# A change to a kernel

A Trainium2 kernel in Tile. Each change is traced through the code before it is run; then its result is given, and at the end why.

## The inputs

From the reference program:

~~~python
D_MODEL = 1024
BATCH = 1
SEQ = 1024
DEPTH = 1
HEAD_DIM = 64
MIX_WIDTH = D_MODEL
N_FOX_HEADS = MIX_WIDTH // (2 * HEAD_DIM)
N_SWA_HEADS = MIX_WIDTH // (2 * HEAD_DIM)
N_SWA_KV_HEADS = 2
SWA_GROUP = N_SWA_HEADS // N_SWA_KV_HEADS
WINDOW = 128
Q_BLOCK = 128
ROPE_THETA = 10000.0
N_MEM = 256
N_XATTN_HEADS = 4
XATTN_HEAD_DIM = D_MODEL // N_XATTN_HEADS
N_GROUPS = 4
EXPERTS_PER_GROUP = 8
N_EXPERTS = N_GROUPS * EXPERTS_PER_GROUP
TOP_K_IN_GROUP = 2
D_EXPERT = 512
ROW_BLOCK = 128
LN_EPS = 1e-5
FOX_W = N_FOX_HEADS * HEAD_DIM
SWA_Q_W = N_SWA_HEADS * HEAD_DIM
SWA_KV_W = N_SWA_KV_HEADS * HEAD_DIM
IN_SIZES = (FOX_W, FOX_W, FOX_W, N_FOX_HEADS, SWA_Q_W, SWA_KV_W, SWA_KV_W)
IN_PROJ_W = sum(IN_SIZES)
kernel_name = 'hybrid_fox_swa_sink_hmoe_deepnorm'
~~~

The reference program's inputs, by name, type and shape:

~~~text
x: float32 [1, 1024, 1024]
mem: float32 [1, 256, 1024]
positions: int32 [1, 1024]
w_in: float32 [1, 1024, 2312]
b_forget: float32 [1, 8]
sinks: float32 [1, 8]
w_mix_out: float32 [1, 1024, 1024]
ln_mix_g: float32 [1, 1024]
ln_mix_b: float32 [1, 1024]
w_xq: float32 [1, 1024, 1024]
w_xkv: float32 [1, 1024, 2048]
w_xout: float32 [1, 1024, 1024]
ln_x_g: float32 [1, 1024]
ln_x_b: float32 [1, 1024]
w_route_group: float32 [1, 1024, 4]
b_route_group: float32 [1, 4]
w_route_expert: float32 [1, 4, 1024, 8]
b_route_expert: float32 [1, 4, 8]
w_exp_gate: float32 [1, 32, 1024, 512]
w_exp_up: float32 [1, 32, 1024, 512]
w_exp_down: float32 [1, 32, 512, 1024]
ln_ffn_g: float32 [1, 1024]
ln_ffn_b: float32 [1, 1024]
~~~

## The kernel

This version passes the check below. Parts that the changes do not touch are left out, as marked.

~~~python
import math
from contextlib import ExitStack
import numpy as np
import concourse.bass as bass
import concourse.tile as tile
from concourse import mybir
from concourse._compat import with_exitstack
F32 = mybir.dt.float32
F32R = mybir.dt.float32r
BF16 = mybir.dt.bfloat16
I32 = mybir.dt.int32
U32 = mybir.dt.uint32
AF = mybir.ActivationFunctionType
OP = mybir.AluOpType
AX = mybir.AxisListType
P = 128
T = 1024
NT = T // P
D = 1024
ND = D // P
NEXP = 32
DE = 512
NEG = -1.0e30
ALPHA = 2.0 ** 0.25
EPS = 1e-5
SLOTS = 46
WSLOTS = 31
CAPE = 1024
FAR = 1 << 20
def f(ap):
    return ap.bitcast(F32)
def MANUAL(tc):
    return None
@with_exitstack
def layer(ctx, tc, xT, x, memT, pos, wqk, wv, wf, wsq, wskv, b_forget, sinks, w_out, g1, b1,
          wxkv, wxqT, wxo, g2, b2, wr, br, wgu, wd, g3, b3, invf, out, dbg=None):
    nc = tc.nc
    consts = ctx.enter_context(tc.tile_pool(name="consts", bufs=1))
    sm = ctx.enter_context(tc.tile_pool(name="small", bufs=2))
    ps = ctx.enter_context(tc.tile_pool(name="ps", bufs=1, space=bass.MemoryType.PSUM))
    dr = ctx.enter_context(tc.tile_pool(name="dr", bufs=1, space=bass.MemoryType.DRAM))
    pools = ExitStack()
    s4p = pools.enter_context(tc.tile_pool(name="s4", bufs=SLOTS))
# ... lines 44 to 46 left out
    def s4(name, shape=(P, 1024), dt=F32):
        return s4p.tile(list(shape), dt, tag="s4", name=name)
    def pw1(name, shape=(P, 512), dt=F32):
        return ps.tile(list(shape), dt, tag="w", name=name, bufs=4)
    def pS(name, shape=(P, 1024)):
        return ps.tile(list(shape), F32, tag="S", name=name, bufs=2)
    pav = pw1
    mm = nc.tensor.matmul
    def split(raw, hi, lo):
        nc.scalar.activation(hi, raw, AF.Copy)
        nc.vector.tensor_sub(lo, raw, f(hi))
    def mm3(o, ah, al, bh, bl, st, sp):
        mm(o, ah, bh, start=st, stop=False, skip_group_check=True)
        mm(o, ah, bl, start=False, stop=False, skip_group_check=True)
        mm(o, al, bh, start=False, stop=sp, skip_group_check=True)
    class Stream:
        def __init__(self, name, srcs, shape, ahead=2):
            self.name, self.srcs, self.shape, self.ahead = name, srcs, list(shape), ahead
            self.raw, self.hl = {}, {}
            self.nl = self.ns = 0
        def load(self, n):
            while self.nl < min(n, len(self.srcs)):
                r = s4(self.name + "r", self.shape)
                nc.sync.dma_start(r, self.srcs[self.nl])
                self.raw[self.nl] = r
                self.nl += 1
        def split(self, n):
            self.load(n)
            while self.ns < min(n, len(self.srcs)):
                hi, lo = s4(self.name + "h", self.shape, F32R), s4(self.name + "l", self.shape, F32R)
                split(self.raw.pop(self.ns), hi, lo)
                self.hl[self.ns] = (hi, lo)
                self.ns += 1
        def get(self, i, pre=1):
            self.split(i + 1)
            self.load(i + 1 + self.ahead)
            self.split(i + 1 + pre)
            return self.hl.pop(i)
    def weave(main, fill):
        for want in main:
            got = 0.0
            while got < want:
                c = next(fill, None)
                if c is None:
                    break
                got += c
    def drain(g):
        for _ in g:
            pass
    def bcast(name, src, pool=None, n=D):
        v_ = s4(name, (P, n)) if pool is None else pool.tile([P, n], F32, name=name)
        nc.gpsimd.dma_start(v_, bass.AP(tensor=src.tensor, offset=src.offset, ap=[[0, P], [1, n]]))
        return v_
    oT_d = dr.tile([NT, P, ND, P], F32, name="oT_d")
    h1_d = dr.tile([T, D], F32, name="h1_d")
    h2_d = dr.tile([T, D], F32, name="h2_d")
    c_d = dr.tile([8, T], F32, name="c_d")
    xr, kvr = [], []
    wf_sb = consts.tile([P, ND, 32], F32, name="wf_sb")
# ... lines 106 to 115 left out
    bf_sb = consts.tile([8, 1], F32, name="bf_sb")
    nc.gpsimd.dma_start(bf_sb, b_forget)
    jp = consts.tile([P, P], I32, name="jp")
    nc.gpsimd.iota(jp, pattern=[[1, P]], base=0, channel_multiplier=-1)
    identF = consts.tile([P, P], F32, name="identF")
    nc.vector.tensor_scalar(identF, jp, 0.0, None, op0=OP.is_equal)
    identR = consts.tile([P, P], F32R, name="identR")
    nc.vector.tensor_copy(identR, identF)
    identB = consts.tile([P, P], BF16, name="identB")
    nc.vector.tensor_copy(identB, identF)
    low = consts.tile([P, P], BF16, name="low")
    nc.vector.tensor_scalar(low, jp, 0.0, None, op0=OP.is_gt)
    onesB = consts.tile([P, P], BF16, name="onesB")
    nc.vector.memset(onesB, 1.0)
    maskW = consts.tile([P, 2, 256], BF16, name="maskW")
    mask0 = consts.tile([P, 2, 256], BF16, name="mask0")
# ... lines 132 to 136 left out
    causal = consts.tile([P, P], BF16, name="causal")
    nc.vector.tensor_scalar(causal, jp, 0.0, -NEG, op0=OP.is_gt, op1=OP.mult)
    sel = consts.tile([P, 8], F32, name="sel")
# ... lines 140 to 142 left out
    SQ = Stream("wsq", [wsq[2 * a:2 * a + 2].rearrange("k p c -> p k c") for a in range(4)], (P, 2, 512))
    WV = Stream("wv", [wv[h, 4 * a:4 * a + 4].rearrange("k p c -> p k c") for h in range(2) for a in range(2)],
                (P, 4, 256))
    QK = Stream("wqk", [wqk[i] for i in range(8)], (P, 8, P))
    WK = Stream("wk", [wxkv[c] for c in range(8)], (P, 8, P))
    WO = Stream("wo", [w_out[k] for k in range(ND)], (P, 1024))
    XQ = Stream("wxq", [wxqT[c] for c in range(8)], (P, 1024))
    WVm = Stream("wvm", [wxkv[8 + c] for c in range(8)], (P, 8, P))
    XO = Stream("wxo", [wxo[c] for c in range(8)], (P, 1024))
    ME = [Stream("mem", [memT[4 * a:4 * a + 4].rearrange("k p m -> p k m") for a in range(2)], (P, 4, 256))
          for _ in range(2)]
    KV = [pS("pkv", (P, 4, 256)) for _ in range(2)]
# ... lines 155 to 184 left out
    if True:
        rt = s4("rt", (P, 4, NT, 32))
        pi = consts.tile([P, NT], I32, name="pi")
        nc.gpsimd.dma_start(pi, pos)
        pf_ = consts.tile([P, NT], F32, name="pf_")
        nc.vector.tensor_copy(pf_, pi)
        iv = consts.tile([P, 32], F32, name="iv")
        nc.gpsimd.dma_start(iv, bass.AP(tensor=invf.tensor, offset=invf.offset, ap=[[0, P], [1, 32]]))
# ... lines 193 to 195 left out
        c1 = 6.28125
        c2_ = float(np.float32(np.round((2 * math.pi - c1) * 2.0 ** 21) / 2.0 ** 21))
        c3 = float(np.float32(2 * math.pi - c1 - c2_))
# ... lines 199 to 206 left out
        lim = 3.1415925
# ... lines 208 to 213 left out
    nsink = consts.tile([P, 8], F32, name="nsink")
    sinkB = consts.tile([P, 8], F32, name="sinkB")
    nc.gpsimd.dma_start(sinkB, bass.AP(tensor=sinks.tensor, offset=sinks.offset, ap=[[0, P], [1, 8]]))
# ... lines 217 to 219 left out
    KH = [s4("KH", dt=F32R) for _ in range(2)]
    KL = [s4("KL", dt=F32R) for _ in range(2)]
    Vs = s4("Vs", (P, NT, P))
    def rope_(o, z, n, t):
        t2 = s4("t2", (P, n, 2, 32))
        z4 = z.rearrange("p (h a d) -> p h a d", a=2, d=32)
        o4 = o.rearrange("p (h a d) -> p h a d", a=2, d=32)
        cb = cosT[:, t, None, :].to_broadcast([P, 2 * n, 32])
        sb = sinT[:, t, None, :].to_broadcast([P, n, 32])
        nc.vector.tensor_mul(o.rearrange("p (h d) -> p h d", d=32), z.rearrange("p (h d) -> p h d", d=32), cb)
        nc.vector.tensor_mul(t2[:, :, 0], z4[:, :, 1], sb)
        nc.vector.tensor_mul(t2[:, :, 1], z4[:, :, 0], sb)
        nc.gpsimd.tensor_sub(o4[:, :, 0], o4[:, :, 0], t2[:, :, 0])
        nc.gpsimd.tensor_add(o4[:, :, 1], o4[:, :, 1], t2[:, :, 1])
    def k_rope(t):
        src = KV[t // 4][:, t % 4]
        nc.scalar.activation(Vs[:, t, :], src[:, 128:256], AF.Copy)
        kt = sm.tile([P, P], F32, name="kt")
        rope_(kt, src[:, 0:128], 2, t)
        nk = sm.tile([P, 4, 2, 64], F32R, name="nk", tag="o2k")
        k3 = kt.rearrange("p (h d) -> p h d", d=64)
        for c in range(2):
            nc.scalar.activation(nk[:, 0:2, c], k3, AF.Copy)
            nc.vector.tensor_sub(nk[:, 2:4, c], k3, f(nk[:, 0:2, c]))
        return nk
    def k_flip(t, nk):
        ts = slice(t * P, t * P + P)
        nk2 = nk.rearrange("p h a d -> p h (a d)")
        pt = pw1("ptk", (P, 4, P), F32R)
        for a in range(4):
            nc.tensor.transpose(pt[:, a], nk2[:, a], identR)
        for g in range(2):
            nc.vector.tensor_copy(KH[g][:, ts], f(pt[:, g]))
            nc.scalar.activation(KL[g][:, ts], f(pt[:, 2 + g]), AF.Copy)
# ... lines 254 to 264 left out
        ns = s4("ns", (P, 8, 2, 64), F32R)
# ... lines 266 to 269 left out
    def q_flip(t):
        n2 = qst[t].rearrange("p h a d -> p h (a d)")
        qs_t = s4("qsw", (P, 8, P), F32R)
        for b in range(2):
            pt = pw1("ptq", (P, 4, P), F32R)
            for a in range(4):
                nc.tensor.transpose(pt[:, a], n2[:, 4 * b + a], identR)
            if b:
                nc.vector.tensor_copy(qs_t[:, 4:8], f(pt))
            else:
                nc.scalar.activation(qs_t[:, 0:4], f(pt), AF.Copy)
        qst[t] = qs_t
    V = {}
    def v_proj(half, t):
        if t % 4 == 0:
            V[half, t // 4] = s4("V", (P, 4, 256))
        pv = pw1("pv", (P, 256))
        ts = slice(t * P, t * P + P)
        for k in range(ND):
            h_, l_ = WV.hl[2 * half + k // 4]
            mm3(pv, xh[k][:, ts], xl[k][:, ts], h_[:, k % 4], l_[:, k % 4], k == 0, k == ND - 1)
            yield 328
        nc.scalar.activation(V[half, t // 4][:, t % 4], pv, AF.Copy)
    def swa_main():
        st = {}
        def score(t, g):
# ... lines 296 to 299 left out
            S = pS("Ss", (P, 4, 256))
# ... lines 301 to 308 left out
        def soft1(t, g):
            S = st[t, g]
            m_ = sm.tile([P, 4], F32, name="m_")
            nc.vector.tensor_reduce(m_, S, axis=AX.X, op=OP.max, negate=True)
            nc.vector.tensor_tensor(m_, m_, nsink[:, 4 * g:4 * g + 4], op=OP.min)
            es = sm.tile([P, 4], F32, name="es")
            nc.vector.tensor_sub(es, m_, nsink[:, 4 * g:4 * g + 4])
            nc.scalar.activation(es, es, AF.Exp)
            l_ = sm.tile([P, 4], F32, name="l_")
# ... lines 318 to 322 left out
        def soft2(t, g):
            p_, l_, es = st[t, g]
            nc.vector.tensor_add(l_, l_, es)
            nc.vector.reciprocal(l_, l_)
            for j in range(4):
                nc.vector.tensor_scalar(p_[:, j], p_[:, j], l_[:, j:j + 1], None, op0=OP.mult)
        def flip(t, g):
            p_ = st[t, g][0]
            pw = s4("ptw", (P, 2, 512))
            for kb in range(2 if t else 1):
                pt = pw1("ptp", (P, 4, P))
                for j in range(4):
                    nc.tensor.transpose(pt[:, j], p_[:, j, kb * P:kb * P + P], identF)
                if kb:
                    nc.vector.tensor_copy(pw[:, kb], pt.rearrange("p a b -> p (a b)"))
                else:
                    nc.scalar.activation(pw[:, kb], pt.rearrange("p a b -> p (a b)"), AF.Copy)
            st[t, g] = pw
        def value(t):
            av = pw1("avs")
            nk = 2 if t else 1
            for kb in range(nk):
                for g in range(2):
                    mm(av[64 * g:64 * g + 64, :], Vs[:, max(t - 1, 0) + kb, 64 * g:64 * g + 64],
                       st[t, g][:, kb], start=kb == 0, stop=kb == nk - 1, skip_group_check=True)
            o_ = sm.tile([P, 4, P], F32, name="osw", tag="o2k")
            nc.scalar.activation(o_.rearrange("p a b -> p (a b)"), av, AF.Copy)
            nc.gpsimd.dma_start(oT_d[t][:, 4:8, :], o_)
# ... lines 351 to 375 left out
    def fill1():
        for t in range(2, NT):
            yield from q_proj(t)
            yield from v_proj(0, t - 2)
        QK.load(2)
        yield from v_proj(0, 6)
        yield from v_proj(0, 7)
        WV.split(4)
        for t in range(NT):
            yield from v_proj(1, t)
            if t == 3:
                QK.split(1)
# ... lines 388 to 406 left out
    def fox_proj(p, res):
        QS = []
        hi, lo = QK.get(2 * p)
# ... lines 410 to 422 left out
        KS = [s4("KS", (P, T), F32R) for _ in range(2)]
        K2 = s4("K2", (P, T), F32R)
        hi, lo = QK.get(2 * p + 1)
# ... lines 426 to 436 left out
        CB = [bcast("cB", c_d[2 * p + h, :]) for h in range(2)]
        res.append((QS, KS, K2, CB))
    def fox_main(p, QS, KS, K2, CB, scale):
        st, PT = {}, {}
        def score(i, h):
# ... lines 442 to 444 left out
            S = pS("S")
# ... lines 446 to 455 left out
            m_ = sm.tile([P, 1], F32, name="fm")
# ... lines 457 to 459 left out
            l_ = sm.tile([P, 1], F32, name="fl")
            nc.scalar.activation(p_[:, 0:n], S[:, 0:n], AF.Exp, bias=m_, scale=-1.0, accum_out=l_)
            st[i, h] = (p_, l_)
        def soft2(i, h):
            n = (i + 1) * P
            p_, l_ = st[i, h]
            nc.vector.reciprocal(l_, l_)
            nc.vector.tensor_scalar(p_[:, 0:n], p_[:, 0:n], l_, None, op0=OP.mult)
        def flip(i, h):
            p_, _ = st.pop((i, h))
            for a in range((i + 4) // 4):
                if i % 2 == 0:
                    PT[i // 2, h, a] = s4("PT", (P, 4, 256))
                w = min(4, i + 1 - 4 * a)
                if (i // 2, h, a) not in PT:
                    PT[i // 2, h, a] = s4("PT", (P, 4, 256))
                pt = pw1("ptf", (P, 4, P))
                for j in range(w):
                    nc.tensor.transpose(pt[:, j], p_[:, (4 * a + j) * P:(4 * a + j + 1) * P], identF)
                dst = PT[i // 2, h, a][:, 0:w, (i % 2) * P:(i % 2) * P + P]
                if a == 0:
                    nc.scalar.activation(dst, pt[:, 0:w], AF.Copy)
                else:
                    nc.vector.tensor_copy(dst, pt[:, 0:w])
        def value(i2):
# ... lines 485 to 495 left out
            o_ = sm.tile([P, 2, P], F32, name="ofx", tag="o2k")
# ... lines 497 to 538 left out
    nhalf = consts.tile([P, 1], F32, name="nhalf")
    nc.vector.memset(nhalf, -0.5)
    def norm1(y, res_, o):
        nc.vector.scalar_tensor_tensor(o, res_, ALPHA, y, op0=OP.mult, op1=OP.add)
        st6 = sm.tile([P, 2, 6], F32, name="st6")
        for a in range(2):
            nc.vector.bn_stats(st6[:, a], o[:, a * 512:a * 512 + 512])
        mv = sm.tile([P, 2], F32, name="mv")
        nc.vector.bn_aggr(mv, st6)
        rs = sm.tile([P, 1], F32, name="rs")
        nc.gpsimd.tensor_scalar(rs, mv[:, 1:2], EPS, None, op0=OP.add)
        nc.gpsimd.tensor_tensor(rs, rs, nhalf, op=OP.pow)
        return mv, rs
    def norm2(t_, mv, rs, g, b, o):
        nc.vector.scalar_tensor_tensor(t_, t_, mv[:, 0:1], g, op0=OP.subtract, op1=OP.mult)
        nc.vector.scalar_tensor_tensor(o, t_, rs, b, op0=OP.mult, op1=OP.add)
# ... lines 555 to 557 left out
    def ld_o(t):
        if t < NT:
            raw_o[t] = s4("ot", (P, ND, P))
            nc.sync.dma_start(raw_o[t], oT_d[t])
    def ld_x(t):
        if t < NT:
            raw_x[t] = s4("xt")
            nc.sync.dma_start(raw_x[t], x[t * P:t * P + P, :])
    def sp_o(t):
        if t < NT:
            a, b = s4("oh", (P, ND, P), F32R), s4("ol", (P, ND, P), F32R)
            split(raw_o.pop(t), a, b)
            o_hl[t] = (a, b)
    h1T, h1s = {}, {}
    def h1_flip(t):
        h1 = h1s.pop(t)
        a_, b_ = s4("h1h", (P, ND, P), F32R), s4("h1l", (P, ND, P), F32R)
        for n in range(2):
            pt = pw1("pth", (P, 4, P))
            for j in range(4):
                nc.tensor.transpose(pt[:, j], h1[:, (4 * n + j) * P:(4 * n + j + 1) * P], identF)
            split(pt, a_[:, 4 * n:4 * n + 4], b_[:, 4 * n:4 * n + 4])
        h1T[t] = (a_, b_)
# ... lines 581 to 634 left out
    def x_flip(t):
        p8 = pxs.pop(t).rearrange("p a (c b) -> p (a c) b", b=P)
        th, tl = s4("Pxh", (P, 8, P), F32R), s4("Pxl", (P, 8, P), F32R)
        for n in range(2):
            pt = pw1("ptx", (P, 4, P))
            for j in range(4):
                nc.tensor.transpose(pt[:, j], p8[:, 4 * n + j], identF)
            split(pt, th[:, 4 * n:4 * n + 4], tl[:, 4 * n:4 * n + 4])
        pTx[t] = (th, tl)
    for t in range(NT):
        a_, b_ = h1T.pop(t)
        S = pS("Sx", (P, 4, 256))
# ... lines 647 to 653 left out
        m_ = sm.tile([P, 4], F32, name="xm")
        nc.vector.tensor_reduce(m_, S, axis=AX.X, op=OP.max)
        nc.vector.tensor_scalar(m_, m_, -0.0625, None, op0=OP.mult)
        p_ = s4("Px", (P, 4, 256))
        l_ = sm.tile([P, 4], F32, name="xl_")
# ... lines 659 to 705 left out
    wr_sb = consts.tile([P, ND, 36], F32, name="wr_sb")
    nc.gpsimd.dma_start(wr_sb, wr)
    brB = bcast("brB", br, consts, 36)
    logit = consts.tile([P, NT, 36], F32, name="logit")
    i36 = consts.tile([P, 36], I32, name="i36")
    nc.gpsimd.iota(i36, pattern=[[1, 36]], base=0, channel_multiplier=0)
    desc = consts.tile([P, 36], F32, name="desc")
    nc.vector.tensor_scalar(desc, i36, -1.0, 64.0, op0=OP.mult, op1=OP.add)
    base = consts.tile([P, 36], F32, name="base")
    nc.vector.tensor_scalar(base[:, 0:4], i36[:, 0:4], 1024.0, None, op0=OP.mult)
    nc.vector.tensor_scalar(base[:, 4:36], i36[:, 4:36], -4.0, 1024.0, op0=OP.add, op1=OP.mult)
    tok = consts.tile([P, NT], I32, name="tok")
    nc.gpsimd.iota(tok, pattern=[[P, NT]], base=0, channel_multiplier=1)
    M36 = consts.tile([P, NT, 36], BF16, name="M36")
    Mc = consts.tile([P, NT + 1, 36], BF16, name="Mc")
    nc.vector.memset(Mc[:, 0], 0.0)
    prow = consts.tile([P, NT, 8], I32, name="prow")
    nc.vector.memset(prow, 0)
    far = s4("far", (P, 512), I32)
    nc.vector.memset(far, FAR)
    y_d = dr.tile([2 * T, D], F32, name="y_d")
# ... lines 727 to 730 left out
    asg = consts.tile([P, NT, 2], I32, name="asg")
    for c in range(2):
        nc.gpsimd.iota(asg[:, :, c], pattern=[[2 * P, NT]], base=c, channel_multiplier=2)
    rec_d = dr.tile([NEXP * CAPE, 1], I32, name="rec_d")
    grec_d = dr.tile([4 * T, 8], I32, name="grec_d")
# ... lines 736 to 738 left out
    def first_max(v, m, n, nt, oh):
        dsc = desc[:, None, 0:n].to_broadcast([P, nt, n])
        nc.vector.tensor_tensor(oh, v, m[:, :, None].to_broadcast([P, nt, n]), op=OP.is_equal)
        nc.vector.tensor_mul(oh, oh, dsc)
        w_ = sm.tile([P, NT], F32, name="w_")
        nc.vector.tensor_reduce(w_[:, 0:nt], oh, axis=AX.X, op=OP.max)
        nc.vector.tensor_tensor(oh, oh, w_[:, 0:nt, None].to_broadcast([P, nt, n]), op=OP.is_equal)
    def route(t0, nt):
        ts = slice(t0, t0 + nt)
        lg = logit[:, ts, 0:4]
        q_ = sm.tile([P, nt, 8], F32, name="rq")
        mg, sg, e1, e2, dx, g1_, g2_ = [q_[:, :, i] for i in range(7)]
        ex = sm.tile([P, nt, 4], F32, name="rex")
        goh = sm.tile([P, nt, 4], F32, name="goh")
        nc.vector.tensor_reduce(mg, lg, axis=AX.X, op=OP.max)
        nc.vector.tensor_sub(ex, lg, mg[:, :, None].to_broadcast([P, nt, 4]))
        nc.scalar.activation(ex, ex, AF.Exp)
        nc.vector.tensor_reduce(sg, ex, axis=AX.X, op=OP.add)
        first_max(lg, mg, 4, nt, goh)
        big = sm.tile([P, nt, 4], F32, name="big")
        nc.vector.tensor_scalar(big, goh, -NEG, NEG, op0=OP.mult, op1=OP.add)
        el = sm.tile([P, nt, 32], F32, name="el")
        for t in range(nt):
# ... lines 762 to 764 left out
        oh1 = sm.tile([P, nt, 32], F32, name="oh1")
        oh2 = sm.tile([P, nt, 32], F32, name="oh2")
        nc.vector.tensor_reduce(e1, el, axis=AX.X, op=OP.max)
        first_max(el, e1, 32, nt, oh1)
        nc.vector.scalar_tensor_tensor(el, oh1, 2.0 * NEG, el, op0=OP.mult, op1=OP.add)
        nc.vector.tensor_reduce(e2, el, axis=AX.X, op=OP.max)
        first_max(el, e2, 32, nt, oh2)
        nc.vector.tensor_sub(dx, e2, e1)
        nc.scalar.activation(dx, dx, AF.Exp)
        nc.vector.scalar_tensor_tensor(sg, dx, 1.0, sg, op0=OP.add, op1=OP.mult)
        gates = prow[:, ts, 3:5].bitcast(F32)
        nc.vector.reciprocal(g1_, sg)
# ... lines 777 to 781 left out
        for t in range(nt):
            mm(pr[:, t], low, M36[:, t0 + t], start=True, stop=False)
            mm(pr[:, t], onesB, Mc[:, t0 + t], start=False, stop=True)
            nc.vector.tensor_add(Mc[:, t0 + t + 1], Mc[:, t0 + t], M36[:, t0 + t])
        rk = sm.tile([P, nt, 36], F32, name="rk")
        nc.vector.tensor_add(rk, pr, base[:, None, :].to_broadcast([P, nt, 36]))
        pw = sm.tile([P, nt, 3], F32, name="pw")
        nc.vector.tensor_mul(goh, goh, rk[:, :, 0:4])
        nc.vector.tensor_mul(oh1, oh1, rk[:, :, 4:36])
        nc.vector.tensor_mul(oh2, oh2, rk[:, :, 4:36])
        nc.vector.tensor_reduce(pw[:, :, 0], goh, axis=AX.X, op=OP.add)
        nc.vector.tensor_reduce(pw[:, :, 1], oh1, axis=AX.X, op=OP.add)
        nc.vector.tensor_reduce(pw[:, :, 2], oh2, axis=AX.X, op=OP.add)
        nc.vector.tensor_copy(prow[:, ts, 1:3], pw[:, :, 1:3])
        nc.vector.tensor_copy(prow[:, ts, 0], tok[:, ts])
        gp = sm.tile([P, NT], I32, name="gp")
        nc.vector.tensor_copy(gp[:, 0:nt], pw[:, :, 0])
        for t in range(nt):
            new = []
            for c in (1, 2):
                new.append(nc.gpsimd.indirect_dma_start(
                    out=rec_d, out_offset=bass.IndirectOffsetOnAxis(ap=prow[:, t0 + t, c:c + 1], axis=0),
                    in_=asg[:, t0 + t, c - 1:c], in_offset=None))
            new.append(nc.gpsimd.indirect_dma_start(
                out=grec_d, out_offset=bass.IndirectOffsetOnAxis(ap=gp[:, t:t + 1], axis=0),
                in_=prow[:, t0 + t, :], in_offset=None))
            for i_ in new:
                for j_ in scat:
                    tc.declare_no_dep(i_.ins, j_.ins, reason="distinct slots")
                scat.append(i_)
    WG = {}
    def ld_w(e, ks):
        if e < NEXP:
            for k in ks:
                w_ = wp.tile([P, 1024], F32, tag="w", name="wgu" if k < ND else "wd")
                nc.sync.dma_start(w_, wgu[e, k * P:k * P + P].rearrange("p a c -> p (a c)") if k < ND
                                  else wd[e, (k - ND) * P:(k - ND + 1) * P])
                WG[e, k] = w_
    h2s, hrs = {}, {}
    def ld_h1(t):
        if t < NT:
            hrs[t] = s4("hr")
            nc.sync.dma_start(hrs[t], h1_d[t * P:t * P + P, :])
    def h2_flip(t):
        h2 = h2s.pop(t)
        h2T = s4("h2T", (P, ND, P))
        for n in range(2):
            pt = pw1("pt2", (P, 4, P))
            for j in range(4):
                nc.tensor.transpose(pt[:, j], h2[:, (4 * n + j) * P:(4 * n + j + 1) * P], identF)
            nc.scalar.activation(h2T[:, 4 * n:4 * n + 4], pt, AF.Copy)
        return h2T
    def h2_route(t, h2T):
        pl = pw1("pl", (P, 36))
        for k in range(ND):
            mm(pl, h2T[:, k], wr_sb[:, k], start=k == 0, stop=k == ND - 1)
        nc.vector.tensor_add(logit[:, t], pl, brB)
        route(t, 1)
    ld_h1(0)
    for t in range(NT):
        th, tl = pTx.pop(t)
        py = pS("py2")
        ld_h1(t + 1)
        for k in range(8):
            for n in range(2):
                c = slice(n * 512, n * 512 + 512)
                mm3(py[:, c], th[:, k], tl[:, k], Bh[k][:, c], Bl[k][:, c], k == 0, k == 7)
            if k == 4 and t > 0:
                h2T = h2_flip(t - 1)
            if k == 6 and t > 0:
                h2_route(t - 1, h2T)
        h2 = s4("h2")
        mv, rs = norm1(py, hrs.pop(t), h2)
        norm2(h2, mv, rs, g2v, b2v, h2)
        nc.gpsimd.dma_start(h2_d[t * P:t * P + P, :], h2)
        h2s[t] = h2
    h2_route(NT - 1, h2_flip(NT - 1))
    if dbg == "h2":
        for t in range(NT):
            d_ = s4("d_")
            nc.sync.dma_start(d_, h2_d[t * P:t * P + P, :])
            nc.sync.dma_start(out[t * P:t * P + P, :], d_)
        return
    pools.close()
    m4p = ctx.enter_context(tc.tile_pool(name="m4", bufs=1, reuse_waits="tile"))
    def m4(name, tag, bufs, shape=(P, 1024), dt=F32):
        return m4p.tile(list(shape), dt, tag=tag, name=name, bufs=bufs)
    wp = ctx.enter_context(tc.tile_pool(name="wp", bufs=WSLOTS, reuse_waits="tile"))
    for e in range(3):
        ld_w(e, range(12))
    g3v, b3v = bcast("g3v", g3, m4p), bcast("b3v", b3, m4p)
    pc = pw1("pc", (P, 36))
    mm(pc, onesB, Mc[:, NT], start=True, stop=True)
    cnt = consts.tile([P, 36], I32, name="cnt")
    nc.vector.tensor_copy(cnt, pc)
    ri = m4("ri", "r0", 3, (NEXP, P), I32)
    nc.gpsimd.dma_start(ri, rec_d.rearrange("(e c) o -> e (c o)", e=NEXP)[:, 0:P])
    rs_ = m4("rs_", "r0", 3, (NEXP, P), I32)
    nc.vector.tensor_scalar(rs_, ri, 1, None, op0=OP.arith_shift_right)
    rf = m4("rf", "r0", 3, (NEXP, 3, P))
    nc.vector.tensor_copy(rf[:, 0], rs_)
    for u in range(2):
        for h in range(2):
            nc.vector.tensor_scalar(rf[:, 1 + u, 64 * h:64 * h + 64], ri[:, 64 * u:64 * u + 64],
                                    2.0, float(h), op0=OP.mult, op1=OP.add)
    pi_ = pw1("pi_", (P, 3, NEXP))
    for c in range(3):
        nc.tensor.transpose(pi_[:, c], rf[:, c], identF[0:NEXP, 0:NEXP])
    idx = consts.tile([P, 3, NEXP], I32, name="idx")
    nc.vector.tensor_copy(idx, pi_)
    half = consts.tile([P, 1], I32, name="half")
    nc.vector.memset(half[0:64], 0)
    nc.vector.memset(half[64:128], 1)
    y4 = y_d.rearrange("r (h c) -> (r h) c", h=2)
    ET = mybir.EngineType
    def gather(dst, src, ix, lim):
        return nc.gpsimd.indirect_dma_start(
            out=dst, out_offset=None, in_=src, in_offset=bass.IndirectOffsetOnAxis(ap=ix, axis=0),
            bounds_check=lim, oob_is_err=False)
    def xp_half(xg, xt_, n):
        pt = pw1("ptg", (P, 4, P))
        for j in range(4):
            nc.tensor.transpose(pt[:, j], xg[:, (4 * n + j) * P:(4 * n + j + 1) * P], identF)
        if n:
            nc.vector.tensor_copy(xt_[:, 4:8], pt)
        else:
            nc.scalar.activation(xt_[:, 0:4], pt, AF.Copy)
    def gateup(xt_, r0, e):
        pg = pw1("pg", (P, 2, 256))
        for k in range(ND):
            w_ = WG[e, k].rearrange("p (a c) -> p a c", a=2)
            for h in range(2):
                mm(pg[64 * h:64 * h + 64], xt_[:, k, r0:r0 + 64], w_[:, :, h * 256:h * 256 + 256],
                   start=k == 0, stop=k == ND - 1, skip_group_check=True)
        a_ = m4("a_", "a_", 3, (P, 256))
        nc.scalar.activation(a_, pg[:, 0], AF.Silu)
        nc.vector.tensor_mul(a_, a_, pg[:, 1])
        return a_
    def aflip(a_, tag="aT", bufs=3):
        pt = pw1("pta", (P, 2, P))
        for c in range(2):
            nc.tensor.transpose(pt[:, c], a_[:, c * P:c * P + P], identF)
        aT = m4("aT", tag, bufs, (P, 2, P))
        nc.vector.tensor_copy(aT, pt)
        return aT
    def down(aT, e, dst):
        py = pw1("pyd")
        for c in range(4):
            for h in range(2):
                mm(py[64 * h:64 * h + 64], aT[:, c % 2, 64 * (c // 2):64 * (c // 2) + 64],
                   WG[e, ND + c][:, h * 512:h * 512 + 512], start=c == 0, stop=c == 3, skip_group_check=True)
        y_ = m4("y_", "y_", 3, (P, 512))
        nc.scalar.activation(y_, py, AF.Copy)
        nc.gpsimd.indirect_dma_start(
            out=y4, out_offset=bass.IndirectOffsetOnAxis(ap=dst, axis=0), in_=y_, in_offset=None,
            bounds_check=4 * T - 1, oob_is_err=False)
    def combine(row):
        gr = sm.tile([P, 8], I32, name="gr")
        nc.gpsimd.dma_start(gr, grec_d[row, :])
        hh, r0, r1 = m4("hh", "r0", 3), m4("r0", "r0", 3), m4("r1", "r0", 3)
        gather(hh, h2_d, gr[:, 0:1], T - 1)
        for c, r_ in ((0, r0), (1, r1)):
            ia = sm.tile([P, 1], I32, name="ia")
            nc.vector.tensor_scalar(ia, gr[:, 0:1], 2.0, float(c), op0=OP.mult, op1=OP.add)
            gather(r_, y_d, ia, 2 * T - 1)
        gt = gr[:, 3:5].bitcast(F32)
        nc.vector.tensor_scalar(r0, r0, gt[:, 0:1], None, op0=OP.mult)
        nc.vector.scalar_tensor_tensor(r0, r1, gt[:, 1:2], r0, op0=OP.mult, op1=OP.add)
        mv, rs = norm1(r0, hh, r1)
        norm2(r1, mv, rs, g3v, b3v, hh)
        nc.gpsimd.indirect_dma_start(
            out=out, out_offset=bass.IndirectOffsetOnAxis(ap=gr[:, 0:1], axis=0),
            in_=hh, in_offset=None, bounds_check=T - 1, oob_is_err=False)
    def more(n_e, e, j):
        with tc.If(n_e > j):
            ix = sm.tile([P, 4], I32, name="ix")
            r0 = e * CAPE + j
            nc.gpsimd.dma_start(ix[:, 0:1], rec_d[r0:r0 + P, :])
            for u in range(2):
                for h in range(2):
                    nc.gpsimd.dma_start(ix[64 * h:64 * h + 64, 2 + u:3 + u],
                                        rec_d[r0 + 64 * u:r0 + 64 * u + 64, :])
            nc.vector.tensor_scalar(ix[:, 1:2], ix[:, 0:1], 1, None, op0=OP.arith_shift_right)
            iu = []
            for u in range(2):
                iu_ = sm.tile([P, 1], I32, name="iu")
                nc.vector.scalar_tensor_tensor(iu_, ix[:, 2 + u:3 + u], 2.0, half, op0=OP.mult, op1=OP.add)
                iu.append(iu_)
            xo, xo_ = m4("xo", "xo", 1), m4("xoT", "xoT", 1, (P, ND, P))
            gather(xo, h2_d, ix[:, 1:2], T - 1)
            xp_half(xo, xo_, 0)
            xp_half(xo, xo_, 1)
            for u in range(2):
                down(aflip(gateup(xo_, 64 * u, e), "aTo", 2), e, iu[u])
    def cmore(n_g, g, j):
        with tc.If(n_g > j):
            combine(slice(g * T + j, g * T + j + P))
    PEN, ACT_, DVE_, POOL = ET.PE, ET.Activation, ET.DVE, ET.Pool
    xgs, xts = {}, {}
    def ld_g(e):
        if e < NEXP:
            xgs[e] = m4("xg", "xg", 2)
            gather(xgs[e], h2_d, idx[:, 0, e:e + 1], T - 1)
    ctx.enter_context(tc.manual_schedule())
    ld_g(0)
    ld_g(1)
    xts[0] = m4("xgT", "xgT", 2, (P, ND, P))
    xp_half(xgs[0], xts[0], 0)
    xp_half(xgs[0], xts[0], 1)
    for e in range(NEXP):
        ld_g(e + 2)
        a0 = gateup(xts[e], 0, e)
        n_e = nc.values_load(cnt[0:1, 4 + e:5 + e], engines=[PEN, ACT_, DVE_, POOL], min_val=0, max_val=T)
        if e + 1 < NEXP:
            xts[e + 1] = m4("xgT", "xgT", 2, (P, ND, P))
            xp_half(xgs[e + 1], xts[e + 1], 0)
        aT0 = aflip(a0)
        if e + 1 < NEXP:
            xp_half(xgs[e + 1], xts[e + 1], 1)
        with tc.If(n_e > 64) as c_:
            a1 = gateup(xts[e], 64, e)
            down(aT0, e, idx[:, 1, e:e + 1])
            down(aflip(a1), e, idx[:, 2, e:e + 1])
            more(n_e, e, P)
            with tc.If(n_e > 2 * P):
                for j in range(2 * P, T, P):
                    more(n_e, e, j)
        with c_.Else():
            down(aT0, e, idx[:, 1, e:e + 1])
        ld_w(e + 3, range(12))
        if e % 8 == 7:
            g = e // 8
            combine(slice(g * T, g * T + P))
            n_g = nc.values_load(cnt[0:1, g:g + 1], engines=[ACT_, DVE_, POOL], min_val=0, max_val=T)
            with tc.If(n_g > P):
                for j in range(P, T, P):
                    cmore(n_g, g, j)
_INVF = (10000.0 ** (-np.arange(32, dtype=np.float64) / 32)).astype(np.float32)
def layout(i):
    a = lambda v: np.ascontiguousarray(np.asarray(v))
    w_in = a(i["w_in"])[0]
    x = a(i["x"])[0]
    wqk = np.stack([w_in[:, o + p * 128:o + p * 128 + 128].reshape(8, 128, 128).transpose(1, 0, 2)
                    for p in range(4) for o in (0, 512)])
    wf = w_in[:, 1536:1544].reshape(8, 128, 8).transpose(1, 0, 2)
    kvq = a(i["w_xkv"])[0].reshape(8, 128, 16, 128).transpose(2, 1, 0, 3)
    wo = a(i["w_mix_out"])[0]
    rows = [wo[:512]]
    for j in range(4):
        for g in range(2):
            r = 512 + (g * 4 + j) * 64
            rows.append(wo[r:r + 64])
    wo = np.concatenate(rows).reshape(8, 128, 1024)
    wre = a(i["w_route_expert"])[0]
    wr = np.concatenate([a(i["w_route_group"])[0], wre.transpose(1, 0, 2).reshape(1024, 32)], axis=1)
    br = np.concatenate([a(i["b_route_group"])[0], a(i["b_route_expert"])[0].reshape(32)])
    wgu = np.stack([a(i["w_exp_gate"])[0], a(i["w_exp_up"])[0]], axis=2)
    return {
        "xT": x.T.reshape(8, 128, 1024), "x": x, "memT": a(i["mem"])[0].T.reshape(8, 128, 256),
        "pos": a(i["positions"])[0].reshape(8, 128).T, "wqk": wqk,
        "wv": w_in[:, 1024:1536].reshape(8, 128, 2, 256).transpose(2, 0, 1, 3), "wf": wf,
        "wsq": w_in[:, 1544:2056].reshape(8, 128, 512), "wskv": w_in[:, 2056:2312].reshape(8, 128, 256),
        "b_forget": a(i["b_forget"])[0][:, None], "sinks": a(i["sinks"])[0], "w_out": wo,
        "g1": a(i["ln_mix_g"])[0], "b1": a(i["ln_mix_b"])[0], "wxkv": kvq,
        "wxqT": a(i["w_xq"])[0].T.reshape(8, 128, 1024), "wxo": a(i["w_xout"])[0].reshape(8, 128, 1024),
        "g2": a(i["ln_x_g"])[0], "b2": a(i["ln_x_b"])[0], "wr": wr.reshape(8, 128, 36).transpose(1, 0, 2),
        "br": br, "wgu": wgu, "wd": a(i["w_exp_down"])[0],
        "g3": a(i["ln_ffn_g"])[0], "b3": a(i["ln_ffn_b"])[0], "invf": _INVF,
    }
def kernel(**inputs):
    import concourse.bacc as _bacc
    import concourse.tile as _tile
    from concourse import mybir as _mybir
    from concourse.bass_utils import run_bass_kernel_spmd as _run
    nc = _bacc.Bacc("TRN2", target_bir_lowering=False, num_devices=1)
    arrays, args = {}, []
    for name, v in layout(inputs).items():
        v = np.ascontiguousarray(v)
        arrays[f"in_{name}_dram"] = v
        args.append(nc.dram_tensor(f"in_{name}_dram", v.shape, _mybir.dt.from_np(v.dtype), kind="ExternalInput").ap())
    out = nc.dram_tensor("out_0_dram", (1024, 1024), _mybir.dt.float32, kind="ExternalOutput").ap()
    with _tile.TileContext(nc) as tc:
        layer(tc, *args, out)
    r = _run(nc, [arrays], core_ids=[0])
    return r.results[0]["out_0_dram"].reshape(1, 1024, 1024)
~~~

## The check

Each version is built for the chip and then run in the instruction-level simulator with its race detector on. The run must end, and the outputs must be finite and agree with the reference within bounds. A version can fail by a data race, a semaphore race, a deadlock, NaN or inf, wrong values, a read of memory that it has not written, or a refusal by the build. The simulator fills memory that was never written with NaN and refuses most reads of bytes that still belong to an earlier tile. Tile gives a tile its slot at its first write; tiles of one tag take their slots in the order in which the code first writes them, while other ready work may be reordered; a deadlock over slots is found when the kernel is built.

## Change 1, to the kernel above

~~~diff
--- before.py
+++ after.py
@@ -874,76 +874,123 @@
     mm(pc, onesB, Mc[:, NT], start=True, stop=True)
     cnt = consts.tile([P, 36], I32, name="cnt")
     nc.vector.tensor_copy(cnt, pc)
-    ri = m4("ri", "r0", 3, (NEXP, P), I32)
-    nc.gpsimd.dma_start(ri, rec_d.rearrange("(e c) o -> e (c o)", e=NEXP)[:, 0:P])
-    rs_ = m4("rs_", "r0", 3, (NEXP, P), I32)
+    NK = 11
+    ri = m4("ri", "r0", 3, (NEXP, 2 * P), I32)
+    nc.gpsimd.dma_start(ri, rec_d.rearrange("(e c) o -> e (c o)", e=NEXP)[:, 0:2 * P])
+    rs_ = m4("rs_", "r0", 3, (NEXP, 2 * P), I32)
+    rf = m4("rf", "xg", 2, (NEXP, 8, P))
+    rf2 = m4("rf2", "xg", 2, (NEXP, 8, P))
+    kinds = {}
+    def kcol(key):
+        n = kinds[key] = len(kinds)
+        return rf[:, n] if n < 8 else rf2[:, n - 8]
     nc.vector.tensor_scalar(rs_, ri, 1, None, op0=OP.arith_shift_right)
-    rf = m4("rf", "r0", 3, (NEXP, 3, P))
-    nc.vector.tensor_copy(rf[:, 0], rs_)
-    for u in range(2):
+    for r0, n in ((0, 64), (64, 64), (P, P)):
+        k_ = kcol(("t", r0))
+        nc.vector.tensor_copy(k_[:, 0:n], rs_[:, r0:r0 + n])
+        if n < P:
+            nc.gpsimd.memset(k_[:, n:P], 0.0)
+    for r0 in (0, 64, P, P + 64):
+        k_ = kcol(("A", r0))
         for h in range(2):
-            nc.vector.tensor_scalar(rf[:, 1 + u, 64 * h:64 * h + 64], ri[:, 64 * u:64 * u + 64],
-                                    2.0, float(h), op0=OP.mult, op1=OP.add)
-    pi_ = pw1("pi_", (P, 3, NEXP))
-    for c in range(3):
-        nc.tensor.transpose(pi_[:, c], rf[:, c], identF[0:NEXP, 0:NEXP])
-    idx = consts.tile([P, 3, NEXP], I32, name="idx")
+            nc.vector.tensor_scalar(k_[:, 64 * h:64 * h + 64], ri[:, r0:r0 + 64], 2.0, float(h),
+                                    op0=OP.mult, op1=OP.add)
+    for r0 in (0, 64, P, P + 64):
+        k_ = kcol(("B", r0))
+        for h in range(4):
+            nc.gpsimd.tensor_scalar(k_[:, 32 * h:32 * h + 32], ri[:, r0:r0 + 32], 4.0, float(h),
+                                    op0=OP.mult, op1=OP.add)
+    assert len(kinds) == NK
+    pi_ = pw1("pi_", (P, NK, NEXP))
+    for c in range(NK):
+        nc.tensor.transpose(pi_[:, c], rf[:, c] if c < 8 else rf2[:, c - 8], identF[0:NEXP, 0:NEXP])
+    idx = consts.tile([P, NK, NEXP], I32, name="idx")
     nc.vector.tensor_copy(idx, pi_)
+    def ix(key, e):
+        return idx[:, kinds[key], e:e + 1]
     half = consts.tile([P, 1], I32, name="half")
     nc.vector.memset(half[0:64], 0)
     nc.vector.memset(half[64:128], 1)
-    y4 = y_d.rearrange("r (h c) -> (r h) c", h=2)
+    y2 = y_d.rearrange("r (h c) -> (r h) c", h=2)
+    y4 = y_d.rearrange("r (h c) -> (r h) c", h=4)
     ET = mybir.EngineType
-    def gather(dst, src, ix, lim):
+    def gather(dst, src, ix_, lim):
         return nc.gpsimd.indirect_dma_start(
-            out=dst, out_offset=None, in_=src, in_offset=bass.IndirectOffsetOnAxis(ap=ix, axis=0),
+            out=dst, out_offset=None, in_=src, in_offset=bass.IndirectOffsetOnAxis(ap=ix_, axis=0),
             bounds_check=lim, oob_is_err=False)
-    def xp_half(xg, xt_, n):
-        pt = pw1("ptg", (P, 4, P))
+    def xp(xg, xt_, r0, n, part):
+        rows = slice(r0, r0 + n)
+        pt = pw1("ptg", (P, 4, n))
         for j in range(4):
-            nc.tensor.transpose(pt[:, j], xg[:, (4 * n + j) * P:(4 * n + j + 1) * P], identF)
-        if n:
-            nc.vector.tensor_copy(xt_[:, 4:8], pt)
+            c = 4 * part + j
+            nc.tensor.transpose(pt[:, j], xg[rows, c * P:c * P + P], identF[rows, rows])
+        dst = xt_[:, 4 * part:4 * part + 4, rows]
+        if part:
+            nc.vector.tensor_copy(dst, pt)
         else:
-            nc.scalar.activation(xt_[:, 0:4], pt, AF.Copy)
-    def gateup(xt_, r0, e):
-        pg = pw1("pg", (P, 2, 256))
-        for k in range(ND):
-            w_ = WG[e, k].rearrange("p (a c) -> p a c", a=2)
-            for h in range(2):
-                mm(pg[64 * h:64 * h + 64], xt_[:, k, r0:r0 + 64], w_[:, :, h * 256:h * 256 + 256],
-                   start=k == 0, stop=k == ND - 1, skip_group_check=True)
-        a_ = m4("a_", "a_", 3, (P, 256))
-        nc.scalar.activation(a_, pg[:, 0], AF.Silu)
-        nc.vector.tensor_mul(a_, a_, pg[:, 1])
-        return a_
-    def aflip(a_, tag="aT", bufs=3):
-        pt = pw1("pta", (P, 2, P))
-        for c in range(2):
-            nc.tensor.transpose(pt[:, c], a_[:, c * P:c * P + P], identF)
-        aT = m4("aT", tag, bufs, (P, 2, P))
-        nc.vector.tensor_copy(aT, pt)
-        return aT
-    def down(aT, e, dst):
-        py = pw1("pyd")
-        for c in range(4):
-            for h in range(2):
-                mm(py[64 * h:64 * h + 64], aT[:, c % 2, 64 * (c // 2):64 * (c // 2) + 64],
-                   WG[e, ND + c][:, h * 512:h * 512 + 512], start=c == 0, stop=c == 3, skip_group_check=True)
-        y_ = m4("y_", "y_", 3, (P, 512))
-        nc.scalar.activation(y_, py, AF.Copy)
-        nc.gpsimd.indirect_dma_start(
-            out=y4, out_offset=bass.IndirectOffsetOnAxis(ap=dst, axis=0), in_=y_, in_offset=None,
-            bounds_check=4 * T - 1, oob_is_err=False)
-    def combine(row):
+            nc.scalar.activation(dst, pt, AF.Copy)
+    class Unit:
+        def __init__(self, R, e, dst, far=False):
+            self.R, self.e, self.dst, self.far = R, e, dst, far
+        def gateup(self, xt_, r0):
+            R, e = self.R, self.e
+            n = P // R
+            w = DE // n
+            pg = pS("pg", (P, 2, w))
+            for k in range(ND):
+                w_ = WG[e, k].rearrange("p (a c) -> p a c", a=2)
+                for h in range(n):
+                    mm(pg[R * h:R * h + R], xt_[:, k, r0:r0 + R], w_[:, :, h * w:h * w + w],
+                       start=k == 0, stop=k == ND - 1, skip_group_check=True)
+            a_ = m4("a_", "a_", 3, (P, w))
+            nc.scalar.activation(a_, pg[:, 0], AF.Silu)
+            nc.vector.tensor_mul(a_, a_, pg[:, 1])
+            self.a = a_
+        def flip(self):
+            nb = 2 if self.R == 64 else 1
+            pt = pw1("pta", (P, nb, P))
+            for c in range(nb):
+                nc.tensor.transpose(pt[:, c], self.a[:, c * P:c * P + P], identF)
+            self.aT = m4("aT", "aTo" if self.far else "aT", 2 if self.far else 3, (P, nb, P))
+            nc.vector.tensor_copy(self.aT, pt)
+        def down(self):
+            R, e = self.R, self.e
+            n = P // R
+            w = D // n
+            py = pw1("pyd", (P, w))
+            for c in range(4):
+                lt = self.aT[:, c % 2, 64 * (c // 2):64 * (c // 2) + 64] if R == 64 else \
+                    self.aT[:, 0, 32 * c:32 * c + 32]
+                for h in range(n):
+                    mm(py[R * h:R * h + R], lt, WG[e, ND + c][:, h * w:h * w + w],
+                       start=c == 0, stop=c == 3, skip_group_check=True)
+            y_ = m4("y_", "y_", 3, (P, w))
+            nc.scalar.activation(y_, py, AF.Copy)
+            nc.gpsimd.indirect_dma_start(
+                out=y2 if R == 64 else y4, out_offset=bass.IndirectOffsetOnAxis(ap=self.dst, axis=0),
+                in_=y_, in_offset=None, bounds_check=2 * T * n - 1, oob_is_err=False)
+        def rest(self):
+            self.flip()
+            self.down()
+    PEN, ACT_, DVE_, POOL = ET.PE, ET.Activation, ET.DVE, ET.Pool
+    EW = [PEN, ACT_, DVE_, POOL]
+    cb = {}
+    def comb_load(g, j):
         gr = sm.tile([P, 8], I32, name="gr")
-        nc.gpsimd.dma_start(gr, grec_d[row, :])
-        hh, r0, r1 = m4("hh", "r0", 3), m4("r0", "r0", 3), m4("r1", "r0", 3)
+        r0_ = g * T + j * P
+        nc.gpsimd.dma_start(gr, grec_d[r0_:r0_ + P, :])
+        if g == 3 and j % 2:
+            hh, r0, r1 = m4("hh", "xg", 2), m4("r0", "xgT", 2), m4("r1", "xgT", 2)
+        else:
+            hh, r0, r1 = m4("hh", "r0", 3), m4("r0", "r0", 3), m4("r1", "r0", 3)
         gather(hh, h2_d, gr[:, 0:1], T - 1)
         for c, r_ in ((0, r0), (1, r1)):
             ia = sm.tile([P, 1], I32, name="ia")
-            nc.vector.tensor_scalar(ia, gr[:, 0:1], 2.0, float(c), op0=OP.mult, op1=OP.add)
+            nc.gpsimd.tensor_scalar(ia, gr[:, 0:1], 2.0, float(c), op0=OP.mult, op1=OP.add)
             gather(r_, y_d, ia, 2 * T - 1)
+        cb[g, j] = (gr, hh, r0, r1)
+    def comb_math(g, j):
+        gr, hh, r0, r1 = cb.pop((g, j))
         gt = gr[:, 3:5].bitcast(F32)
         nc.vector.tensor_scalar(r0, r0, gt[:, 0:1], None, op0=OP.mult)
         nc.vector.scalar_tensor_tensor(r0, r1, gt[:, 1:2], r0, op0=OP.mult, op1=OP.add)
@@ -952,70 +999,123 @@
         nc.gpsimd.indirect_dma_start(
             out=out, out_offset=bass.IndirectOffsetOnAxis(ap=gr[:, 0:1], axis=0),
             in_=hh, in_offset=None, bounds_check=T - 1, oob_is_err=False)
-    def more(n_e, e, j):
-        with tc.If(n_e > j):
-            ix = sm.tile([P, 4], I32, name="ix")
-            r0 = e * CAPE + j
-            nc.gpsimd.dma_start(ix[:, 0:1], rec_d[r0:r0 + P, :])
+    def when(cond, fn, *a):
+        if cond is None:
+            fn(*a)
+        else:
+            with tc.If(cond):
+                fn(*a)
+    def blocks(e, n_e, j, xo):
+        if j > 1:
+            iw = sm.tile([P, 4], I32, name="iw")
+            r0 = e * CAPE + j * P
+            nc.gpsimd.dma_start(iw[:, 0:1], rec_d[r0:r0 + P, :])
             for u in range(2):
                 for h in range(2):
-                    nc.gpsimd.dma_start(ix[64 * h:64 * h + 64, 2 + u:3 + u],
+                    nc.gpsimd.dma_start(iw[64 * h:64 * h + 64, 2 + u:3 + u],
                                         rec_d[r0 + 64 * u:r0 + 64 * u + 64, :])
-            nc.vector.tensor_scalar(ix[:, 1:2], ix[:, 0:1], 1, None, op0=OP.arith_shift_right)
+            nc.vector.tensor_scalar(iw[:, 1:2], iw[:, 0:1], 1, None, op0=OP.arith_shift_right)
             iu = []
             for u in range(2):
                 iu_ = sm.tile([P, 1], I32, name="iu")
-                nc.vector.scalar_tensor_tensor(iu_, ix[:, 2 + u:3 + u], 2.0, half, op0=OP.mult, op1=OP.add)
+                nc.vector.scalar_tensor_tensor(iu_, iw[:, 2 + u:3 + u], 2.0, half, op0=OP.mult, op1=OP.add)
                 iu.append(iu_)
-            xo, xo_ = m4("xo", "xo", 1), m4("xoT", "xoT", 1, (P, ND, P))
-            gather(xo, h2_d, ix[:, 1:2], T - 1)
-            xp_half(xo, xo_, 0)
-            xp_half(xo, xo_, 1)
-            for u in range(2):
-                down(aflip(gateup(xo_, 64 * u, e), "aTo", 2), e, iu[u])
-    def cmore(n_g, g, j):
-        with tc.If(n_g > j):
-            combine(slice(g * T + j, g * T + j + P))
-    PEN, ACT_, DVE_, POOL = ET.PE, ET.Activation, ET.DVE, ET.Pool
-    xgs, xts = {}, {}
+            gather(xo, h2_d, iw[:, 1:2], T - 1)
+        else:
+            iu = [ix(("A", j * P + 64 * u), e) for u in range(2)]
+        xo_ = m4("xoT", "xoT", 1, (P, ND, P))
+        for part in range(2):
+            xp(xo, xo_, 0, P, part)
+        def run(u, R, dst):
+            un = Unit(R, e, dst, True)
+            un.gateup(xo_, 64 * u)
+            un.rest()
+        for u in range(2):
+            lo = j * P + 64 * u
+            if j > 1:
+                with tc.If(n_e > lo):
+                    run(u, 64, iu[u])
+            else:
+                with tc.If(n_e > lo + 32) as c2:
+                    run(u, 64, iu[u])
+                with c2.Else():
+                    with tc.If(n_e > lo):
+                        run(u, 32, ix(("B", lo), e))
+    xgs, xts, ns = {}, {}, {}
     def ld_g(e):
         if e < NEXP:
+            ns[e] = nc.values_load(cnt[0:1, 4 + e:5 + e], engines=EW, min_val=0, max_val=T)
             xgs[e] = m4("xg", "xg", 2)
-            gather(xgs[e], h2_d, idx[:, 0, e:e + 1], T - 1)
+            gather(xgs[e][0:64], h2_d, idx[0:64, kinds["t", 0], e:e + 1], T - 1)
+            with tc.If(ns[e] > 64):
+                gather(xgs[e][64:128], h2_d, idx[0:64, kinds["t", 64], e:e + 1], T - 1)
+    def nxt(e, part):
+        if e < NEXP:
+            xp(xgs[e], xts[e], 0, 64, part)
     ctx.enter_context(tc.manual_schedule())
     ld_g(0)
     ld_g(1)
     xts[0] = m4("xgT", "xgT", 2, (P, ND, P))
-    xp_half(xgs[0], xts[0], 0)
-    xp_half(xgs[0], xts[0], 1)
+    nxt(0, 0)
+    nxt(0, 1)
     for e in range(NEXP):
-        ld_g(e + 2)
-        a0 = gateup(xts[e], 0, e)
-        n_e = nc.values_load(cnt[0:1, 4 + e:5 + e], engines=[PEN, ACT_, DVE_, POOL], min_val=0, max_val=T)
+        n_e = ns[e]
         if e + 1 < NEXP:
             xts[e + 1] = m4("xgT", "xgT", 2, (P, ND, P))
-            xp_half(xgs[e + 1], xts[e + 1], 0)
-        aT0 = aflip(a0)
-        if e + 1 < NEXP:
-            xp_half(xgs[e + 1], xts[e + 1], 1)
-        with tc.If(n_e > 64) as c_:
-            a1 = gateup(xts[e], 64, e)
-            down(aT0, e, idx[:, 1, e:e + 1])
-            down(aflip(a1), e, idx[:, 2, e:e + 1])
-            more(n_e, e, P)
-            with tc.If(n_e > 2 * P):
-                for j in range(2 * P, T, P):
-                    more(n_e, e, j)
-        with c_.Else():
-            down(aT0, e, idx[:, 1, e:e + 1])
+        xo = m4("xo", "xo", 1)
+        with tc.If(n_e > P):
+            gather(xo, h2_d, ix(("t", P), e), T - 1)
+        with tc.If(n_e > 32) as c1:
+            u0 = Unit(64, e, ix(("A", 0), e))
+            u0.gateup(xts[e], 0)
+            nxt(e + 1, 0)
+            u0.flip()
+            nxt(e + 1, 1)
+            with tc.If(n_e > 64) as c2:
+                for part in range(2):
+                    xp(xgs[e], xts[e], 64, 64, part)
+                u0.down()
+                with tc.If(n_e > 96) as c3:
+                    u1 = Unit(64, e, ix(("A", 64), e))
+                    u1.gateup(xts[e], 64)
+                    u1.rest()
+                    with tc.If(n_e > P):
+                        blocks(e, n_e, 1, xo)
+                    with tc.If(n_e > 2 * P):
+                        for j in range(2, T // P):
+                            with tc.If(n_e > j * P):
+                                blocks(e, n_e, j, xo)
+                with c3.Else():
+                    u1 = Unit(32, e, ix(("B", 64), e))
+                    u1.gateup(xts[e], 64)
+                    u1.rest()
+            with c2.Else():
+                u0.down()
+        with c1.Else():
+            u0 = Unit(32, e, ix(("B", 0), e))
+            u0.gateup(xts[e], 0)
+            nxt(e + 1, 0)
+            u0.flip()
+            nxt(e + 1, 1)
+            u0.down()
         ld_w(e + 3, range(12))
-        if e % 8 == 7:
-            g = e // 8
-            combine(slice(g * T, g * T + P))
-            n_g = nc.values_load(cnt[0:1, g:g + 1], engines=[ACT_, DVE_, POOL], min_val=0, max_val=T)
-            with tc.If(n_g > P):
-                for j in range(P, T, P):
-                    cmore(n_g, g, j)
+        ld_g(e + 2)
+        if e >= 8:
+            g, j = e // 8 - 1, e % 8
+            if j == 0:
+                n_g = nc.values_load(cnt[0:1, g:g + 1], engines=[DVE_, POOL], min_val=0, max_val=T)
+            if j > 0:
+                when(n_g > (j - 1) * P, comb_math, g, j - 1)
+            when(n_g > j * P, comb_load, g, j)
+            if j == 7:
+                when(n_g > j * P, comb_math, g, j)
+    g = 3
+    n_g = nc.values_load(cnt[0:1, g:g + 1], engines=[DVE_, POOL], min_val=0, max_val=T)
+    for j in range(8):
+        when(n_g > j * P, comb_load, g, j)
+        if j > 0:
+            when(n_g > (j - 1) * P, comb_math, g, j - 1)
+    when(n_g > 7 * P, comb_math, g, 7)
 _INVF = (10000.0 ** (-np.arange(32, dtype=np.float64) / 32)).astype(np.float32)
 def layout(i):
     a = lambda v: np.ascontiguousarray(np.asarray(v))
~~~

### Trace

1. The diff, hunk by hunk.
- Hunk 1a: `ri`, `rs_` widen to (32, 256); `rf` and new `rf2` (32, 8, 128) move to tag "xg" (bufs 2); 11 index kinds, some written by GpSimd; `pi_` and `idx` become (128, 11, 32).
- Hunk 1b: views `y2`, `y4`; `xp` transposes a row range; `Unit` runs 64 or 32 rows; `pg` moves from tag "w" to tag "S"; "a_", "aT", "y_", "pyd" take varying shapes.
- Hunk 1c: `combine` splits into `comb_load` and `comb_math`, joined by `cb`; tags "r0", "xg", "xgT", `gr`, `ia`.
- Hunk 2a: `when` and `blocks` replace `more`, `cmore`; `xo` is passed in.
- Hunk 2b: `ld_g` gathers 64 rows, and 64 more under an If; the expert loop nests Ifs; `ld_g(e + 2)` moves to the end; combines are staggered over separate Ifs.

2. Space and index tiles. `rf` is 8·128·4 = 4096 bytes, the size of an "xg" slot; `ri` is 1 KiB in a 4 KiB slot. `idx` grows from 384 to 1408 bytes. Kinds: 3 + 4 + 4 = 11 = NK; `rf` gets columns 0..7, `rf2` columns 0..2, and the transposes read exactly those, the "t" halves being completed by the memset. `pi_` is 11·32·4 = 1408 bytes, inside one 2 KiB bank. `rf`, `rf2` hold both "xg" slots until the transposes, which depend on nothing later. The fill of `rec_d` and `grec_d` (lines 736 to 738) is left out; reading 256 records per expert rests on it.

3. Index values. Kind "B", r0 = 0: partition 32h + i holds 4·rec + h. With rec ≤ 2047 the maximum is 8191 = `2 * T * n - 1` for n = 4. For n = 2, 4095 matches `y2`. A FAR record gives 2^21 or 2^22, exact in fp32 and beyond either bound.

4. Unit with R = 32. `pg` is (128, 2, 128); matmul h writes partitions 32h..32h+31 with DE columns 128h onward. The Trainium skill (PSUM) states that a first matmul clears bits per bank and quadrant, so the four groups stay apart. After the flip `aT[:, 0, 32c:32c+32]` is chunk c of DE, paired with `WG[e, ND + c]`; output columns 256h match row 4·rec + h of `y4`. The arithmetic is consistent, and rows 32..63 are skipped only for n_e ≤ 32.

5. Row coverage. n_e = 80: the gather of rows 64..127 runs under `ns[e] > 64`, `xp(..., 64, 64, part)` under `n_e > 64`, and the Else of c3 handles rows 64..95. n_e = 140: `blocks(j=1)` runs R = 32 on rows 128..159 and skips u = 1. Every read of the upper half sits under the condition that wrote it. The transpose takes `xg[64:128]` with `identF[64:128, 64:128]`, same start partition.

6. Where does a tile get its slot? At its first write. In the old code every tile first written inside an If (`xo`, `hh`, `r0`, `r1`, `gr`) was also last read inside that If, and `xts[e+1]`, `aT0` were first written outside. The new code breaks this in three places, taken next.

7. `xts[e + 1]`. It is declared outside, but its first write is `nxt(e + 1, 0)` inside `tc.If(n_e > 32) as c1`. It is written again in `c1.Else()` and read in trip e + 1 by `u0.gateup(xts[e], 0)` in another If. Trip 0: slot A holds `xts[0]`, `xts[1]` takes B inside c1. Trip 1: `xts[2]` needs A, last read in trip 0, so it is free. The count closes, and both arms write columns 0..63, so the data closes too. Open remains a slot acquired in one arm and written in the other. The Trainium skill does not say how that is treated.

8. `xo`, tag "xo", bufs 1. First write: `gather(xo, ...)` in `tc.If(n_e > P)`. Readers: `blocks(e, n_e, 1, xo)` under n_e > 32, 64, 96, 128. For n_e = 200 both run; for n_e = 64 neither. `blocks` with j ≥ 2 rewrites the same tile after the j = 1 transposes. Data closes; the slot is again taken in one conditional block and last used in another.

9. Combine tiles, groups 0..2. Trip e = 8: `comb_load(0, 0)` fills all three "r0" slots inside one If. Trip 9: `comb_math(0, 0)` reads them in another If, then `comb_load(0, 1)` reuses them. Trip 15: math 6, load 7, math 7. Conditions pair up (`n_g > j * P` for both). `ri` and `rs_` are finished by then. Group g's `y_d` scatters end at e = 8g + 7, before the first load at 8g + 8. No slot count is exceeded.

10. Group 3. j = 0: load into "r0"; j = 1: load into one "xg" and both "xgT" slots, then math 0; j = 2: load into "r0", freed by math 0, then math 1; j = 3: "xgT" freed by math 1. `xts[30]`, `xts[31]`, `xgs[31]` end in trip 31. `gr` (bufs 2): `gr2` needs the slot of `gr0`, freed by math 0's scatter, already issued. At j = 7 load 7 follows math 5, then math 6 and math 7. No cycle among slots.

11. PSUM and registers. "w" has 4 slots; in c1 with n_e > 64 the order up to `u0.down()` is ptg, pta, ptg, ptg, ptg, pyd, each evacuated at once. `pg` uses one of two "S" slots. `ns[e]`, `ns[e+1]`, `ns[e+2]` and `n_g` overlap on DVE and Pool; the loads moved from mid-trip to `ld_g` and only read `cnt`, written once earlier.

12. Neighbours on GpSimd. `ia` is now computed on GpSimd between the `gr` DMA and the gather that reads it. The Trainium skill (GPSIMD Engine Reference) warns that consecutive Pool instructions are no barrier, so this needs the semaphore Tile derives from the tile access. Operands are SBUF only, as GpSimd requires. The removed DVE op takes only its own cross-engine waits along.

13. Weighing. Shapes, indices, written ranges and slot counts close in steps 2 to 5 and 9 to 11, so wrong values, NaN and a slot-count deadlock are unlikely. What does not close is new in kind: `xts[e+1]`, `xo` and the combine tiles get their slot at a first write inside a conditional block and live on beyond it, while an If is scheduled as one discrete unit; `xts[1]` in trip 0 is met first. This structure is the same on every schedule and is seen at build time, ahead of any run-time effect. The printed lines show the structure but not the builder's rule, so confidence is moderate. A refusal by the build is expected; a pass, or a race from a reuse wait in a skipped arm, comes next.

Verdict before the run: the build refuses it (chance of passing: 30 in 100).

### Result

The version passed the check.

## Why change 1 passed

A near version deadlocked:

~~~text
DeadlockException: Deadlock detected!
Tile hh_46603 (needed by I-46600, BassTileConditionalBlock from kernel.py::1003) is waiting for a slot of tag 'r0' of pool 'm4' (bufs=3); all of that tag's slots are held by hh_46584, r0_46585, r1_46586.
If the tiles on a line above must be live at the same time, raise bufs= for their tag or give some of them another tag.
  line 1160, in kernel: with _tile.TileContext(nc) as tc:
~~~

From that version to this one:

~~~diff
--- before.py
+++ after.py
@@ -980,5 +980,8 @@
         r0_ = g * T + j * P
         nc.gpsimd.dma_start(gr, grec_d[r0_:r0_ + P, :])
-        hh, r0, r1 = m4("hh", "r0", 3), m4("r0", "r0", 3), m4("r1", "r0", 3)
+        if g == 3 and j % 2:
+            hh, r0, r1 = m4("hh", "xg", 2), m4("r0", "xgT", 2), m4("r1", "xgT", 2)
+        else:
+            hh, r0, r1 = m4("hh", "r0", 3), m4("r0", "r0", 3), m4("r1", "r0", 3)
         gather(hh, h2_d, gr[:, 0:1], T - 1)
         for c, r_ in ((0, r0), (1, r1)):
~~~

The tightest place is the closing loop for `g = 3`, where `when(n_g > j * P, comb_load, g, j)` comes before `comb_math` of block j − 1. Two sets of `hh`, `r0`, `r1` are therefore live together: six tiles, while tag "r0" has 3 slots. The branch `if g == 3 and j % 2:` sends the odd blocks to `m4("hh", "xg", 2), m4("r0", "xgT", 2), m4("r1", "xgT", 2)`, tags that the expert loop has finished with. Load 2 then reuses "r0" after math 0, and load 3 reuses "xgT" after math 1.

The near version puts every block on "r0". Its message has `hh_46603` waiting while `hh_46584`, `r0_46585`, `r1_46586` hold all three slots. These are likely blocks 1 and 0 of group 3: the holders are last read in `comb_math(3, 0)`, written after the waiting load. Groups 0 to 2 use "r0" alone in both versions and are safe because `comb_math, g, j - 1` precedes `comb_load, g, j` there.

The rule comes from the message: tiles live at the same time need enough `bufs` or another tag. That deadlock was found while building, so no program existed. The pass comes from the simulator; the chip was not run.

The trace in hindsight. Step 13 went wrong. It wrote "A refusal by the build is expected" after conceding that the lines show "the structure but not the builder's rule". It assumed, from the doubt raised in steps 6 to 8, that a tile first written inside one If cannot be read in another. No printed line or skill page states such a rule, and the build accepted `xts[e + 1]`, `xo` and the combine tiles. The trace's own counts pointed to a pass: step 7 found "The count closes" and both arms writing columns 0..63, steps 8 and 9 paired each read with its write condition, and step 10 closed the real risk through the odd-block tags.

One correction to step 11: `ns[e]` and `ns[e+2]` do not overlap in program order, since `ld_g(e + 2)` follows the last use of `n_e`. Step 13 is also wrong that `xts[1]` is met first: in trip 0 the gather into `xo` under `tc.If(n_e > P)` is written before `c1`. In step 10, `xts[30]` is last read in trip 30, not in trip 31, which leaves the slot count unchanged. The byte, index and slot counts of steps 2 to 5, 9 and 10 recount correctly.

To carry over. When a change splits a load and its use into separate If blocks and issues the next load before the previous use, count the tiles live together per tag against `bufs`, in the order the code writes them. In this kernel, a tile living across If blocks under matching conditions was no fault in itself.
